# A change to a kernel

A Trainium2 kernel in raw Bass. Each change is traced through the code before it is run; then its result is given, and at the end why.

## The inputs

From the reference program:

~~~python
D_MODEL = 1024
BATCH = 1
SEQ = 256
DEPTH = 1
A_HEADS = 8
A_HEAD_DIM = 64
A_WIDTH = A_HEADS * A_HEAD_DIM
MOBA_BLOCK = 256
MOBA_TOPK = 3
MOBA_Q_CHUNK = 32
B_HEADS = 8
B_NOPE = 64
B_ROPE = 32
B_V = 64
B_WIDTH = B_HEADS * B_V
Q_LORA = 256
KV_LORA = 128
MLA_Q_BLOCK = 128
PEER_HEADS = 8
PEER_NKEYS = 128
PEER_EXPERTS = PEER_NKEYS * PEER_NKEYS
PEER_HALF = 128
PEER_QDIM = 2 * PEER_HALF
PEER_TOPK = 16
PEER_TOKEN_CHUNK = 128
ROPE_THETA = 10000.0
RMS_EPS = 1e-6
IN_WIDTHS = (A_WIDTH, A_WIDTH, A_WIDTH, Q_LORA, KV_LORA, B_ROPE, D_MODEL, D_MODEL)
IN_TOTAL = 3 * A_WIDTH + Q_LORA + KV_LORA + B_ROPE + 2 * D_MODEL
DEPTH_2 = 2
PLE_DIM = 256
N_EVEN = (DEPTH_2 + 1) // 2
N_ODD = DEPTH_2 // 2
A_WIDTH_2 = D_MODEL // 2
A_GROUPS = 4
A_GROUP_DIM = A_WIDTH_2 // A_GROUPS
A_CHUNK = 128
B_HEADS_2 = 4
B_HEAD_DIM = (D_MODEL // 2) // B_HEADS_2
B_WIDTH_2 = B_HEADS_2 * B_HEAD_DIM
B_CONV = 4
B_CHUNK = 64
C_HEADS = 8
C_HEAD_DIM = D_MODEL // (2 * C_HEADS)
Q_BLOCK = 128
def setup_inputs(seed=0):
    out = dict(first_inputs(seed))
    for name, value in second_inputs(seed + 1).items():
        if name != "x":
            out[name + "_2"] = value
    return out
def setup_inputs(seed=0):
    import zlib
    import numpy as np
    out = dict(_drawn_inputs(seed))
    spreads = {}
    factors = {'mix_norm_g': 7.725,
     'q_norm_g': 8.0,
     'kv_norm_g': 8.0,
     'ffn_norm_g': 26.08,
     'gmlp_v_gain_2': 3.643,
     'gdn_a_log_2': 3.092,
     'attn_q_gain_2': 2.991,
     'attn_k_gain_2': 3.301,
     'diff_lambda_2': 5.582,
     'ln_ple_2': 5.002}
    for name, (base, spread) in spreads.items():
        noise = np.random.default_rng([zlib.crc32(name.encode()), seed]).standard_normal(out[name].shape)
        drawn = base * np.exp(spread * noise) if base else spread * noise
        out[name] = __import__('jax').numpy.asarray(drawn.astype(out[name].dtype))
    for name, factor in factors.items():
        out[name] = (out[name] * factor).astype(out[name].dtype)
    return out
~~~

## The kernel

This version passes the check below. Parts that the changes do not touch are left out, as marked.

~~~python
from contextlib import ExitStack
import math
import numpy as np
import concourse.bass as bass
from concourse import mybir
F32 = mybir.dt.float32
F32R = mybir.dt.float32r
BF16 = mybir.dt.bfloat16
U32 = mybir.dt.uint32
I32 = mybir.dt.int32
ACT = mybir.ActivationFunctionType
ALU = mybir.AluOpType
AX_X = mybir.AxisListType.X
P = 128
SEQ, D = 256, 1024
NT = SEQ // P
KD = D // P
# ... lines 18 to 31 left out
D_FF = 4 * D
PLE = 256
LAM_INIT = 0.8 - 0.6 * math.exp(-0.3)
RING = 4
# ... lines 36 to 38 left out
T_START, T_QUERY, T_EXPERTS, T_EVEN, T_MLP, T_PLE, T_ODD = 0, 1, 2, 3, (4, 7), (5, 8), 6
# ... lines 40 to 57 left out
def chunk_plan():
# ... lines 59 to 62 left out
    def cols(name, src, blocks):
        first[name] = len(plan)
        plan.extend((src, "col", n, 0, D) for n in blocks)
    rows("qk", "w_in", range(KD), 0, 1024)
    rows("vc", "w_in", range(KD), 1024, VC_W)
    rows("ga", "w_in", range(KD), 1024 + VC_W, 1024)
    rows("gb", "w_in", range(KD), 2048 + VC_W, 1024)
# ... lines 70 to 73 left out
    rows("wout", "w_out", range(KD), 0, D)
# ... lines 75 to 77 left out
    rows("zba", "w_in_e", range(KD), 2560, 520)
    cols("qkv_e", "w_qkv_e", range(12))
    rows("uv", "w_in_e", range(KD), 0, 1024)
    rows("out_e", "w_out_e", range(KD), 0, D)
    for layer in range(2):
        if layer:
            for n, name in enumerate(("q1", "k1", "v1")):
                rows(name, "w_qkv_o", range(KD), n * D, D)
            rows("out_o", "w_out_o", range(KD), 0, D)
        first[f"mlp{layer}"] = len(plan)
        for f in range(D_FF // P + 1):
            if f < D_FF // P:
                plan.append((f"w_mlp1_{layer}", "col", f, 0, D))
# ... lines 91 to 93 left out
        rows(f"gate{layer}", f"w_gate_{layer}", range(KD), 0, D)
    return plan, first
PLAN, FIRST = chunk_plan()
# ... lines 97 to 148 left out
                          ("lam_exp", 1), ("qk_root", 2), ("o1_ss", 4)]),
    **share("small_dve", [("angles", 1), ("cn", 1), ("rope_a", 1), ("cT", 3), ("rope_q", 1),
                          ("rope_k", 1), ("rope_b", 2), ("y", 4), ("best", 1), ("picks", 1),
                          ("x_final", 4), ("sp", 2), ("g_ready", 1), ("k_map", 1),
                          ("q_map", 1), ("kb_map", 1), ("kd_factor", 1), ("y0", 1), ("oc", 2), ("lam_dots", 2),
                          ("o1", 2)]),
    **share("small_pool", [("l2_r", 1), ("v_mean", 1), ("vb", 1), ("v_r", 1), ("gv", 1), ("kd", 1),
                           ("dec_q", 1), ("zg", 1), ("o_r", 2),
                           ("o1_r", 4)]),
    **share("small_pe", [("gcT", 2), ("gcrow", 2), ("mix", 2)]),
}
def program(nc, ins, out):
    ctx = ExitStack()
    with ctx:
        base = -(-nc.sbuf_base // 32) * 32
        def at(name, offset, shape, dtype=F32):
            return nc.alloc_sbuf_tensor_at(name, shape, dtype, offset=base + offset)
        sems = {}
        def sem(name):
            name = SHARED.get(name, (name, 0))[0]
            if name not in sems:
                sems[name] = ctx.enter_context(nc.semaphore(name))
            return sems[name]
        def upto(name, value):
            return value + SHARED.get(name, (name, 0))[1]
        KB = 1024
        BIG, HT, MISC = 48 * KB, 176 * KB, 192 * KB
        w_raw = at("w_raw", 0, [P, RING, 1024])
        w_hi = at("w_hi", 16 * KB, [P, RING, 1024], F32R)
# ... lines 178 to 183 stand in the diff
            t = at(name, misc_at[0], shape, dtype)
            misc_at[0] += -(-size // 32) * 32
            return t
        ident = small("ident", [P, P])
        iota_row = small("iota_row", [P, P])
        cols = small("cols", [P, C_ALL])
        GT_AT = misc_at[0]
        gT = small("gT", [P, SEQ])
        small("spare", [P, SEQ])
        i1T = small("i1T", [P, SEQ], BF16)
        i2T = small("i2T", [P, SEQ], BF16)
        HOT2 = misc_at[0]
        hot2 = small("hot2", [P, 2, 4, NKEYS])
        IS1 = misc_at[0]
        small("spare1", [P, SEQ])
        HOT1 = misc_at[0]
        hot1 = small("hot1", [P, 2, 4, NKEYS])
        small("spare2", [P, SEQ])
        W0_hi = at("W0_hi", HOT2, [P, 2, SEQ], F32R)
        W0_lo = at("W0_lo", HOT1, [P, 2, SEQ], F32R)
        causal = at("causal", GT_AT, [P, 3 * P])
        causal1 = at("causal1", HOT2 + 2 * KB, [P, 3 * P])
        WST = at("WST", HOT2, [P, M_G, P])
        masks = at("masks", GT_AT, [P, 6, P])
        ones = at("ones", HOT2 + 3 * KB + KB // 2, [P, P])
        dist = at("dist", IS1, [P, 3 * P])
        ss = small("ss", [P, 2, 2])
# ... lines 211 to 231 left out
        def big(name, kb, shape, dtype=F32):
            assert kb * KB + 4 * int(np.prod(shape[1:])) <= 128 * KB, name
            return at(name, BIG + int(kb * KB), shape, dtype)
# ... lines 235 to 277 left out
        W_hi = at("W_hi", HT, [P, 4, SEQ], F32R)
        W_lo = at("W_lo", HT + 12 * KB, [P, 4, SEQ], F32R)
        XB = at("XB", HT + 4 * KB, [P, NT, D])
        rows = big("rows", 0, [P, R_ALL])
        hq_hi = big("hq_hi", 0, [P, KD, SEQ], F32R)
        hq_lo = big("hq_lo", 8, [P, KD, SEQ], F32R)
# ... lines 284 to 307 left out
        N4T = big("N4T", 9, [P, NT, G_H, P])
        N8 = big("N8", 13, [P, NT, G_H, P])
        YI = big("YI", 17, [P, NT, G_H, P])
        YIT = big("YIT", 93, [P, NT, G_H, P])
        L1T = big("L1T", 105, [P, NT, G_H, P])
        P1 = big("P1", 109, [P, NT, G_H, P])
        L2T = big("L2T", 113, [P, NT, G_H, P])
        P2 = big("P2", 9, [P, NT, G_H, P])
        Ut = big("Ut", 45, [P, NT, G_H, P])
        wT = big("wT", 57, [P, NT, G_H, P])
        qkT = big("qkT", 13, [P, NT, G_H, P])
        Vn = big("Vn", 113, [P, NT, G_H, P])
        St = big("St", 117, [P, G_H, P])
        Ot = big("Ot", 17, [P, NT, G_H, P])
        DG = big("DG", 105, [P, NT, G_H, P])
        OC = big("OC", 37, [P, NT, D])
        decATm = big("decATm", 113, [P, NT, G_H, P])
        Q1 = big("Q1", 9, [P, NT, D])
        K1 = big("K1", 17, [P, NT, D])
        V1 = big("V1", 25, [P, NT, D])
        QKT = big("QKT", 33, [P, 16, SEQ])
        ALIBI = big("ALIBI", 49, [P, C_H, 3 * P])
        S1 = big("S1", 61, [P, 2, 3 * P])
        PR1 = big("PR1", 64, [P, 4, 3 * P])
        PT1 = big("PT1", 70, [P, 2, 3 * P])
        O1 = big("O1", 73, [P, NT, D])
        SQ = big("SQ", 81, [P, NT, D])
# ... lines 335 to 340 stand in the diff
        p_lo = big("p_lo", 45, [P, 2, SEQ], F32R)
        GT = big("GT", 89, [P, NT, D])
        G2 = big("G2", 81, [P, NT, D])
        x_dram = ins["x"].rearrange("(t p) d -> p t d", p=P)
        out_dram = out.rearrange("(t p) d -> p t d", p=P)
        x_spill = nc.dram_tensor("x_spill", [P, NT * D], F32).ap()
        acc = [ctx.enter_context(nc.psum_tensor(f"acc{i}", [P, 512], F32)) for i in range(4)]
        col = [ctx.enter_context(nc.psum_tensor(f"col{i}", [P, 512], F32)) for i in range(2)]
        mb = [ctx.enter_context(nc.psum_tensor(f"mb{i}", [P, 512], F32)) for i in range(2)]
        norm_banks = [col[0], col[1], mb[0], mb[1]]
        def banks_of(turn):
            return acc if turn == T_EXPERTS else norm_banks
        def gain_of(turn, k):
            n = 8 * GAINS.index(TURNS[turn]) + k
            return cols[:, n:n + 1]
        def have_rstd(eng, which, t=NT - 1):
            eng.wait_ge(sem("rstd"), NT * which + t + 1)
        iota_ps = acc[0][:, 0:P]
        first_ps = acc[0][:, P:P + SEQ]
        index_ps = acc[1]
        is_ps = acc[1]
        gelu_ps = [acc[2], acc[3]]
        block = ctx.enter_context(nc.Block())
        def src_of(j):
            name, kind, b, c0, width = PLAN[j]
            if kind == "col":
                return ins[name][b]
# ... lines 368 to 383 left out
        def acc_full(eng, g, bank):
            if bank < 3:
                eng.wait_ge(sem("acc_full"), 3 * GROUPS.index(g) + bank + 1)
            else:
                used(eng, last_of[g])
        def used(eng, j, i=0):
            eng.wait_ge(sem(f"used{j % RING}"), upto(f"used{j % RING}", j // RING + i + 1))
        @block.sync
        def _(sp):
            sp.dma_start(X[:, 0, :], x_dram[:, 0, :]).then_inc(sem("x0_in"), 16)
            sp.dma_start(cols[:, :], ins["cols"]).then_inc(sem("cols_in"), 16)
            def load(j, src=None, i=0):
                s = j % RING
                use = j // RING + i
                if j >= RING:
# ... lines 399 to 401 left out
                sp.dma_start(w_raw[:, s, 0:width], src_of(j) if src is None else src).then_inc(
                    sem(f"raw{s}"), 16)
            j = 0
            while j < len(PLAN):
                if j == RING:
# ... lines 407 to 413 left out
                if j == FIRST["zba"]:
                    used(sp, V0 + 1)
# ... lines 416 to 422 left out
                if j in LOOPS:
                    with sp.Fori(0, LOOPS[j]) as i:
                        for q in range(4):
                            name, kind, b = PLAN[j + q][:3]
                            n = i * (PLAN[j + 4 + q][2] - b) + b
                            src = ins[name][n] if kind == "col" else ins[name][bass.ds(n * P, P), :]
# ... lines 429 to 440 left out
        def _(pe):
            mm = nc.tensor.matmul
            def chunk_in(j, i=0):
                pe.wait_ge(sem(f"hi{j % RING}"), upto(f"hi{j % RING}", j // RING + i + 1))
                pe.wait_ge(sem(f"lo{j % RING}"), upto(f"lo{j % RING}", j // RING + i + 1))
            def row_chunk(j, i, hi, lo, first, last, freed=None, second_half=None):
                s = j % RING
                chunk_in(j, i)
                for t in range(NT):
                    if t and second_half:
                        second_half()
                    for n, (a, b) in enumerate(splits_of(j)):
# ... lines 453 to 455 left out
                        mm(o, hi(t), w_hi[:, s, a:b], start=first, stop=False)
                        mm(o, hi(t), w_lo[:, s, a:b], start=False, stop=False)
                        m = mm(o, lo(t), w_hi[:, s, a:b], start=False, stop=last)
                        if last and 2 * t + n < 3:
                            m.then_inc(sem("acc_full"), 1)
                m.then_inc(sem(f"used{s}"), 1)
            def row_group(g, freed, hi=None, lo=None, blocks=None, norm=None, before=None,
                          stream=None):
                j0 = FIRST[g]
                hi = hi or (lambda k: lambda t: hT_hi[:, k, t * P:(t + 1) * P])
                lo = lo or (lambda k: lambda t: hT_lo[:, k, t * P:(t + 1) * P])
                count = last_of[g] - j0 + 1
                for k in range(count):
                    b = k if blocks is None else blocks[k]
                    if norm is not None:
                        block_in(norm, k)
                    if stream and b % 2 == 0:
                        pe.wait_ge(sem(stream + "_E"), upto(stream + "_E", b // 2 + 1))
                    if before and k == before[0]:
                        before[1]()
                    row_chunk(j0 + k, 0, hi(b), lo(b), k == 0, k == count - 1, freed)
            def col_chunk(j, i, bank, norm=None, hi=hT_hi, lo=hT_lo):
                s = j % RING
                chunk_in(j, i)
                wh = w_hi[:, s, :].rearrange("p (k n) -> p k n", k=KD)
                wl = w_lo[:, s, :].rearrange("p (k n) -> p k n", k=KD)
                o = col[bank][:, 0:SEQ]
                for k in range(KD):
                    if norm is not None:
                        block_in(norm, k)
# ... lines 486 to 491 stand in the diff
                    k = 2 * b + kk
                    m = pe.transpose(banks_of(turn)[b][:, kk * SEQ + t * P:kk * SEQ + (t + 1) * P],
                                     src[:, t, k * P:(k + 1) * P], ident[:, :])
                if t == NT - 1:
                    m.then_inc(sem("xnT"), 1)
            def raw_T(turn, ev):
                for t in range(NT):
                    for b in range(4):
                        if b % 2 == 0:
                            pe.wait_ge(sem(ev), upto(ev, 2 * t + b // 2 + 1))
                        turn_part(turn, X, t, b)
            def block_in(norm, k):
                pe.wait_ge(sem("hT"), KD * norm + max(k, 1) + 1)
            def fills(name, banks, n0=0):
                for b, parts in enumerate(banks):
                    if b + n0 >= 2:
                        pe.wait_ge(sem(name + "_E"), upto(name + "_E", b + n0 - 1))
                    for c, src in parts:
                        rows_, n = src.shape[1], src.shape[0]
                        m = pe.transpose(mb[b % 2][0:rows_, c:c + n], src, ident[:, :])
                    m.then_inc(sem(name + "_T"), 1)
            pe.wait_ge(sem("ident"), 2)
            for b in range(4):
                for t in range(NT):
                    if b == 0:
                        pe.wait_ge(sem("x1_in" if t else "x0_in"), 16)
                    turn_part(T_START, X, t, b)
            row_group("qk", None, norm=T_START)
# ... lines 520 to 552 left out
            def scores(u):
# ... lines 554 to 556 left out
                mm(col[u % 2][:, 0:P], q[:, 0:P], k[:, 0:P], start=True, stop=True)
                mm(col[u % 2][:, P:3 * P], q[:, P:2 * P], k, start=True, stop=True).then_inc(
# ... lines 559 to 566 left out
            def values(u, pt, v, o, done):
                mm(o(0), pt[:, 0:P], v(0), start=True, stop=True)
                mm(o(1), pt[:, P:2 * P], v(0), start=True, stop=False)
                mm(o(1), pt[:, 2 * P:3 * P], v(1), start=False, stop=True).then_inc(sem(done), 1)
# ... lines 571 to 602 left out
            for n in range(16):
# ... lines 604 to 610 left out
                col_chunk(FIRST["query"] + n, 0, n % 2, norm=T_QUERY if n == 0 else None,
# ... lines 612 to 614 left out
            for t in range(NT):
                for b in range(4):
# ... lines 617 to 619 left out
                    for q in range(4):
                        n = 4 * b + q
                        m = mm(mb[f % 2][:, q * P:(q + 1) * P], QPT[:, n, t * P:(t + 1) * P],
                               KST[:, n, :], start=True, stop=True)
                    m.then_inc(sem("scT"), 1)
            def u_chunk(q, r):
# ... lines 626 to 628 left out
                col_chunk(U0 + q, r, q % 2)
            def gates(s):
# ... lines 631 to 633 left out
                for t in range(QUAD):
                    m = mm(mb[s % 2][:, t * P:(t + 1) * P], hot2[:, s % 2, t, :],
# ... lines 636 to 648 left out
            block_in(T_EXPERTS, KD - 1)
# ... lines 650 to 672 left out
            row_group("zba", "ev_v", norm=T_EVEN)
            pe.wait_ge(sem("ones"), 1)
            pe.wait_ge(sem("r_diag"), 1)
            for t in range(NT):
                m = mm(mb[0][:, t * P:(t + 1) * P], ones[:, :], RD[:, t, :], start=True, stop=True)
            m.then_inc(sem("r_row"), 1)
            for n in range(12):
                if n >= 2:
                    pe.wait_ge(sem("conv"), n - 1)
                col_chunk(FIRST["qkv_e"] + n, 0, n % 2)
# ... lines 683 to 689 left out
            for t in range(NT):
                if t == 0:
                    pe.wait_ge(sem("g_ready"), upto("g_ready", 1))
                mm(mb[t][:, 0:G_H], masks[:, 2, :], stat[:, 16 + 4 * t:20 + 4 * t], start=True,
                   stop=True).then_inc(sem("gcT"), 1)
            for t in range(NT):
# ... lines 696 to 698 left out
                mm(acc[t][:, :], ones[:, :], DG[:, t, :, :].rearrange("p h f -> p (h f)"),
# ... lines 700 to 718 left out
            def out_chunk(k):
                row_chunk(FIRST["out_e"] + k, 0, lambda t: hT_hi[:, k, t * P:(t + 1) * P],
                          lambda t: hT_lo[:, k, t * P:(t + 1) * P], k == 0, k == KD - 1)
# ... lines 722 to 724 left out
            for s, (result, lhsT, rhs, need) in enumerate(SOLVE):
                if s == 4:
                    pe.wait_ge(sem("y0"), upto("y0", 1))
                if s == MIX_AT:
                    pe.wait_ge(sem("gv"), upto("gv", 1))
                    pe.wait_ge(sem("wst"), 1)
                    for t in range(NT):
                        for g in range(M_G):
                            m = mm(mb[t][:, g * P:(g + 1) * P], WST[:, g, :],
# ... lines 734 to 741 left out
                for t in range(NT):
# ... lines 743 to 749 left out
                    for h in range(G_H):
                        m = mm((acc + col)[n % 6][:, h * P:(h + 1) * P], maps[lhsT][:, t, h, :],
# ... lines 752 to 758 left out
            for c in range(SEQ // G_CH):
                t, r0 = c // 2, G_CH * (c % 2)
                r = slice(r0, r0 + G_CH)
                if c:
                    pe.wait_ge(sem("state"), c)
                    pe.wait_ge(sem("o_E"), c)
                    for h in range(G_H):
                        m = mm(col[0][r, h * P:(h + 1) * P], wT[:, t, h, r], St[:, h, :],
                               start=True, stop=True)
                    m.then_inc(sem("wS"), 1)
                    for h in range(G_H):
                        mm(col[1][r, h * P:(h + 1) * P], qdT[:, t, h, r], St[:, h, :],
                           start=h == 0, stop=False, skip_group_check=True)
                pe.wait_ge(sem("v_new"), c + 1)
                if c < SEQ // G_CH - 1:
                    for h in range(G_H):
                        m = mm(mb[c % 2][:, h * P:(h + 1) * P], KDt[r, t, h, :], Vn[r, t, h, :],
                               start=True, stop=True)
                    m.then_inc(sem("dS"), 1)
                for h in range(G_H):
                    m = mm(col[1][r, h * P:(h + 1) * P], qkT[r, t, h, r], Vn[r, t, h, :],
                           start=c == 0 and h == 0, stop=True, skip_group_check=True)
                m.then_inc(sem("o_T"), 1)
                out_chunk(c)
            pe.wait_ge(sem("oc"), upto("oc", 2))
            fills("oc", oc_blocks(1), n0=2)
            for k in range(KD // 2, KD):
                if k % 2 == 0:
                    pe.wait_ge(sem("oc_E"), upto("oc_E", k // 2 + 1))
                out_chunk(k)
            def mlp(layer, freed):
                j0 = FIRST[f"mlp{layer}"]
                f0 = layer * D_FF // P
                def w1_bank(j):
                    return ((j - j0 + 1) // 2) % 2
                def w2_slot(j):
                    return ((j - j0 - 2) // 2) % 2 if j != last_of[f"mlp{layer}"] else 1
# ... lines 796 to 802 stand in the diff
                    row_chunk(j, i, lambda t: H_hi[:, slot, t * P:(t + 1) * P],
                              lambda t: H_lo[:, slot, t * P:(t + 1) * P], first, last,
                              freed if first else None)
                first_product(0, j0, 0)
                first_product(1, j0 + 1, 0)
                second_product(0, j0 + 2, 0, True, False)
                j = j0 + MLP_SKIP
                with pe.Fori(0, MLP_ROUNDS) as r:
                    first_product(2 * r + 2, j, r)
                    second_product(2 * r + 1, j + 1, r, False, False)
                    first_product(2 * r + 3, j + 2, r)
                    second_product(2 * r + 2, j + 3, r, False, False)
                second_product(D_FF // P - 1, last_of[f"mlp{layer}"], 0, False, True)
            def gated_projection(layer):
                turn = T_PLE[layer]
                pe.wait_ge(sem("p_split"), layer + 1)
                row_group(f"ple{layer}", f"ev_mlp{layer}",
                          lambda k: lambda t: p_hi[:, k, t * P:(t + 1) * P],
                          lambda k: lambda t: p_lo[:, k, t * P:(t + 1) * P],
                          before=(1, lambda: raw_T(turn, f"ev_mlp{layer}")))
                row_group(f"gate{layer}", f"ev_ple{layer}", norm=turn)
            raw_T(T_MLP[0], "ev_out_e")
            mlp(0, "ev_out_e")
            gated_projection(0)
            raw_T(T_ODD, "x_ple0")
            row_group("q1", "ev_gate0", norm=T_ODD)
            row_group("k1", "ev_q1")
            row_group("v1", "ev_k1")
# ... lines 831 to 836 left out
            def scores1(w):
# ... lines 838 to 841 left out
                mm(col[w % 2][:, 0:P], q[:, 0:P], k[:, 0:P], start=True, stop=True)
                mm(col[w % 2][:, P:3 * P], q[:, P:2 * P], k, start=True, stop=True).then_inc(
# ... lines 844 to 865 left out
            raw_T(T_MLP[1], "ev_out_o")
# ... lines 867 to 869 left out
        def _(act):
# ... lines 871 to 876 left out
            def split(j, i=0):
                s = j % RING
                act.wait_ge(sem(f"raw{s}"), upto(f"raw{s}", (j // RING + 1 + i) * 16))
                if j >= RING:
                    used(act, j - RING, i)
                w = PLAN[j][4] if j < len(PLAN) else D
                f(w_hi[:, s, 0:w], w_raw[:, s, 0:w], ACT.Copy).then_inc(sem(f"hi{s}"), 1)
# ... lines 884 to 888 left out
            def norm(n, name):
# ... lines 890 to 895 left out
            def turned(turn, dst=hT_hi, first=None):
                for k in range(KD):
                    if k % 2 == 0:
                        act.wait_ge(sem("xnT"), 4 * turn + k // 2 + 1)
                    f(dst[:, k, :], banks_of(turn)[k // 2][:, (k % 2) * SEQ:(k % 2 + 1) * SEQ],
                      ACT.Copy, scale=gain_of(turn, k)).then_inc(sem("hT_hi"), 1)
# ... lines 902 to 912 left out
            def stream_hi(name, fills=range(4)):
                for b in fills:
                    act.wait_ge(sem(name + "_T"), upto(name + "_T", b + 1))
                    f(hT_hi[:, 2 * b:2 * b + 2, :].rearrange("p k s -> p (k s)"), mb[b % 2][:, :],
                      ACT.Copy).then_inc(sem(name + "_H"), 1)
# ... lines 918 to 947 left out
            for b in range(4):
                act.wait_ge(sem("qa_T"), upto("qa_T", b + 1))
                f(QTA[:, 2 * b:2 * b + 2, :].rearrange("p a s -> p (a s)"), mb[b % 2][:, :],
                  ACT.Copy).then_inc(sem("qa_E"), 1)
            for b in range(1, 8, 2):
                act.wait_ge(sem("qb_T"), upto("qb_T", b + 1))
                f(QTB[0:B_DK, 2 * b:2 * b + 2, :].rearrange("p a s -> p (a s)"), mb[1][0:B_DK, :],
                  ACT.Copy).then_inc(sem("qb_A"), 1)
            def copy_probs(u, dst, full, free, n, signal):
# ... lines 957 to 959 left out
                f(dst[:, n % 2, :], mb[n % 2][:, 0:3 * P], ACT.Copy).then_inc(sem(signal), 1)
# ... lines 961 to 977 left out
            norm(1, "ev_wout")
            turned(T_QUERY, hq_hi)
            have_rstd(act, R_QUERY)
            f(XN[:, 1, :], X[:, 1, :], ACT.Copy, scale=rstd[:, 1:2]).then_inc(sem("xn1"), 1)
            for n in range(16):
# ... lines 983 to 985 left out
                used(act, FIRST["query"] + n)
                f(QPT[:, n, :], col[n % 2][:, 0:SEQ], ACT.Copy).then_inc(sem("qp"), 1)
            for b in range(8):
                act.wait_ge(sem("scT"), b + 1)
                f(SC[:, b // 4, 4 * (b % 4):4 * (b % 4) + 4, :].rearrange("p a n -> p (a n)"),
                  mb[b % 2][:, :], ACT.Copy, scale=rstd[:, b // 4:b // 4 + 1]).then_inc(sem("sc"), 1)
            def u_chunk(q, r):
                split(U0 + q + AHEAD, r)
                used(act, U0 + q, r)
                f(act_e[:, r * 4 + q, :], col[q % 2][:, 0:SEQ], ACT.Gelu).then_inc(sem("gelu"), 1)
            def u_chunk_gated(s):
                n, known = HALF + s, QUAD * (s + 1)
                split(U0 + n + AHEAD)
                used(act, U0 + n)
                if s >= 2:
                    act.wait_ge(sem("u_gated"), s - 1)
                x = f(gelu_ps[s % 2][:, 0:known], col[n % 2][:, 0:known], ACT.Gelu)
                if known < SEQ:
                    x = f(act_e[:, n, known:SEQ], col[n % 2][:, known:SEQ], ACT.Gelu)
# ... lines 1005 to 1017 left out
            def first_hi(q):
                f(W0_hi[:, q, :], act_e[:, q, :], ACT.Copy).then_inc(sem("W_hi"), 1)
# ... lines 1020 to 1023 left out
            def gated_hi(r, q):
                c = 4 * r + q % 4 if q < 4 else 4 * (r + 1) + q % 4
                q, n = q % 4, r if q < 4 else r + 1
                if not (isinstance(c, int) and c < 4):
                    used(act, V0 + q, n - 1)
                f(W_hi[:, q, :], act_e[:, c, :], ACT.Copy).then_inc(sem("W_hi"), 1)
# ... lines 1030 to 1040 left out
            norm(2, "ev_v")
            turned(T_EVEN)
            split_to(FIRST["zba"] + 5)
            norm(3, "x_final")
            split_to(FIRST["qkv_e"] + 3)
            act.wait_ge(sem("r12"), 1)
            for t in range(NT):
# ... lines 1048 to 1051 left out
                f(stat[:, 8 * t:8 * t + 8], acc[2 * t + 1][:, 0:8], ACT.Copy,
# ... lines 1053 to 1106 left out
            def times_egc(dst, src, ready, name):
                act.wait_ge(sem(ready), upto(ready, 1))
                for t in range(NT):
                    for h in range(G_H):
                        x = f(dst[:, t, h, :], src[:, t, h, :], ACT.Copy,
# ... lines 1112 to 1114 left out
            for n in range(1, 8, 2):
                act.wait_ge(sem("fT_T"), upto("fT_T", n + 1))
                f(fT[:, n % 4, n // 4, :, :].rearrange("p h d -> p (h d)"), mb[1][:, :],
                  ACT.Copy).then_inc(sem("fT_A"), 1)
            times_egc(KBE, KBt, "kb_map", "kbe")
            plain = {"N2": N2, "N2T": N2T, "N4": N4, "N4T": N4T, "N8": N8, "P1": P1, "P2": P2,
                     "u": Ut, "wT": wT}
            for s, (result, _, _, _) in enumerate(SOLVE):
                if s == GMLP_T_AT:
                    stream_hi("oc", range(2))
                if result == "u":
                    split_to(FIRST["out_e"] + 4)
                for t in range(NT):
                    if result in PLAIN:
                        n = NT * s + t
                        act.wait_ge(sem("sv"), n + 1)
                        f(plain[result][:, t, :, :].rearrange("p h f -> p (h f)"),
                          (acc + col)[n % 6][:, :], ACT.Copy).then_inc(sem("sv_A"), 1)
            for t in range(NT):
                split_to(FIRST["out_e"] + (6 if t == 0 else KD))
                act.wait_ge(sem("o_E"), 2 * t + 2)
                for h in range(G_H):
                    x = f(decA[:, t, h, :], Ot[:, t, h, :], ACT.Square, scale=G_DK ** -0.5,
                          accum_out=stat[:, 4 * t + h:4 * t + h + 1])
                x.then_inc(sem("o_ss"), 1)
            stream_hi("oc", range(2, 4))
            def mlp(layer):
                j0 = FIRST[f"mlp{layer}"]
                f0 = layer * D_FF // P
                def relu2(blk, j, i, s):
# ... lines 1145 to 1150 stand in the diff
                split_to(j0 + 4)
                relu2(0, j0, 0, 0)
                split_to(j0 + 5)
                relu2(1, j0 + 1, 0, 1)
                split_to(j0 + MLP_SKIP + AHEAD)
                j = j0 + MLP_SKIP
                with act.Fori(0, MLP_ROUNDS) as r:
                    for q in range(4):
                        split(j + q + AHEAD, r)
                        if q % 2 == 0:
                            relu2(2 * r + 2 + q // 2, j + q, r, (q // 2) % 2)
                done[0] = j + 4 * MLP_ROUNDS + AHEAD
            def gated_projection(layer):
                split_to(FIRST[f"ple{layer}"] + 3)
                norm(5 + 3 * layer, f"ev_mlp{layer}")
                turned(T_PLE[layer])
                split_to(FIRST[f"gate{layer}"] + KD + 3)
                evacuate(f"gate{layer}", halves(GT), ACT.Sigmoid, f"ev_gate{layer}", R_PLE[layer])
            def per_layer_in(layer):
                nc.scalar.dma_start(p_raw[:, :, :], ins["p"][layer]).then_inc(sem("p_in"), 16)
            split_to(FIRST["mlp0"] + 3)
            norm(4, "ev_out_e")
            per_layer_in(0)
            turned(T_MLP[0])
            mlp(0)
            gated_projection(0)
            split_to(FIRST["q1"] + 3)
            norm(6, "x_ple0")
# ... lines 1179 to 1213 left out
            norm(7, "ev_out_o")
            per_layer_in(1)
            turned(T_MLP[1])
# ... lines 1217 to 1220 left out
        def _(pool):
# ... lines 1222 to 1240 left out
            def rest(j, i=0):
                s = j % RING
                pool.wait_ge(sem(f"hi{s}"), upto(f"hi{s}", j // RING + 1 + i))
                if j >= RING:
                    used(pool, j - RING, i)
                w = PLAN[j][4]
                g.tensor_tensor(w_lo[:, s, 0:w], w_raw[:, s, 0:w], w_hi[:, s, 0:w].bitcast(F32),
                                ALU.subtract).then_inc(sem(f"lo{s}"), 1)
            def block_masks():
                pool.wait_ge(sem("gate"), STEPS)
                used(pool, V0 + 1)
# ... lines 1252 to 1284 left out
            def row_rstd():
                for t in range(NT):
                    r = slice(t, t + 1)
                    pool.wait_ge(sem("ss"), 4 * norms[0] + 2 * t + 2)
                    then(g.tensor_tensor(ms[:, r], ss[:, t, 0:1], ss[:, t, 1:2], ALU.add), "ms")
                    then(g.tensor_scalar(ms[:, r], ms[:, r], EPS, None, ALU.add), "ms")
# ... lines 1291 to 1297 left out
            def delta_and_gmlp_maps():
# ... lines 1299 to 1306 left out
                then(g.tensor_scalar(gvar[:, :], gvar[:, :], 1.0 / P, EPS, ALU.mult, ALU.add),
# ... lines 1308 to 1310 left out
                for t in range(NT):
                    for m in range(M_G):
                        i = 4 * t + m
                        x = UV[:, t, 512 + m * P:512 + (m + 1) * P]
                        last = g.tensor_scalar(x, x, gsum[:, i:i + 1], gvar[:, i:i + 1], ALU.add,
# ... lines 1316 to 1335 left out
            while j < len(PLAN):
# ... lines 1337 to 1361 left out
                if j == FIRST["out_e"]:
                    pool.wait_ge(sem("l2_ss"), upto("l2_ss", 1))
                    then(g.tensor_scalar(sq16[:, :], sq16[:, :], EPS, None, ALU.add), "pool")
# ... lines 1365 to 1368 left out
                if j == FIRST["out_o"] + 4:
                    for n in range(2 * NT):
                        r = sq16[:, 4 * n:4 * n + 4]
                        pool.wait_ge(sem("o1_ss"), upto("o1_ss", n + 1))
                        then(g.tensor_scalar(r, r, EPS, None, ALU.add), "pool")
# ... lines 1374 to 1376 left out
                if j in (FIRST["out_e"] + 6, FIRST["mlp0"]):
# ... lines 1378 to 1380 left out
                    then(g.tensor_scalar(r, r, EPS, None, ALU.add), "pool")
# ... lines 1382 to 1385 left out
        def _(dve):
# ... lines 1387 to 1404 left out
            def turned(turn, hi=hT_hi, lo=hT_lo, first=None):
                for k in range(KD):
                    if k % 2 == 0:
                        dve.wait_ge(sem("hT_hi"), KD * turn + k + 2)
                    v.scalar_tensor_tensor(
# ... lines 1410 to 1412 left out
                        op0=ALU.mult, op1=ALU.subtract).then_inc(sem("hT"), 1)
                    if first and k == 1:
                        first()
            def stream_T(name, fills=range(4)):
                for b in fills:
                    dve.wait_ge(sem(name + "_H"), upto(name + "_H", b + 1))
                    k = slice(2 * b, 2 * b + 2)
                    v.tensor_tensor(hT_lo[:, k, :].rearrange("p k s -> p (k s)"), mb[b % 2][:, :],
                                    hT_hi[:, k, :].bitcast(F32).rearrange("p k s -> p (k s)"),
# ... lines 1422 to 1427 left out
            def evac(g, dst, which=None):
                if which is not None:
                    have_rstd(dve, which)
                for t, n, a in banks(g):
                    o = dst(t, n)
                    if which is None:
# ... lines 1434 to 1439 left out
            def residual(g, old=X):
                for t, n, a in banks(g):
                    c = slice(n * 512, (n + 1) * 512)
                    if g.startswith("mlp"):
                        x = v.scalar_tensor_tensor(out=X[:, t, c], in0=a[:, :], scalar=rsq[:, t:t + 1],
                                                   in1=old[:, t, c], op0=ALU.mult, op1=ALU.add)
                    else:
                        x = v.tensor_tensor(X[:, t, c], a[:, :], old[:, t, c], ALU.add)
# ... lines 1448 to 1453 left out
            def first_lo():
                dve.wait_ge(sem("hi0"), 1)
                v.tensor_tensor(w_lo[:, 0, :], w_raw[:, 0, :], w_hi[:, 0, :].bitcast(F32),
# ... lines 1457 to 1465 left out
            for ph in range(2):
                then(v.tensor_scalar(ang_k[:, :, ph, :], ang[:, :, ph, :], 1 / (2 * math.pi),
                                     0.25 * ph, ALU.mult, ALU.add))
            then(v.tensor_scalar(ang_k[:, :, :, :], ang_k[:, :, :, :], ROUND, None, ALU.add))
# ... lines 1470 to 1472 left out
            for turn in TURN:
                then(v.scalar_tensor_tensor(out=a_flat, in0=k_flat, scalar=-turn, in1=a_flat,
                                            op0=ALU.mult, op1=ALU.add))
            then(v.tensor_scalar(ang[:, :, 1, :], ang[:, :, 1, :], math.pi / 2, None, ALU.add))
# ... lines 1477 to 1487 left out
            def rotate(dst1, dst2, x1, x2, shape, axis, f0, f1, tmp, name):
                cos, sin = (ang[:, :, ph, f0:f1] if axis is None else
                            over(ang[:, :, ph, f0:f1], shape, axis) for ph in (1, 0))
# ... lines 1491 to 1494 left out
                then(v.tensor_tensor(dst2, tmp[2], tmp[3], ALU.add), name)
# ... lines 1496 to 1524 left out
            def masked(dst, src, mask, top, scale, name):
                for t, (a, b) in enumerate(((0, P), (P, 3 * P))):
                    i = v.tensor_tensor_reduce(dst[:, a:b], src[:, a:b], mask[:, a:b], 1.0, LOWEST,
                                               ALU.add, ALU.max, top[:, t:t + 1])
# ... lines 1529 to 1542 left out
            for u in range(A_H + B_H):
# ... lines 1544 to 1546 left out
                masked(Sm[:, u % 2, :], col[u % 2], causal, mx[:, u, :],
# ... lines 1548 to 1555 left out
            for t, n, a in banks("br_b"):
# ... lines 1557 to 1560 left out
                go(v.tensor_tensor(M[:, t, c], M[:, t, c], M2[:, t, c], ALU.add), "merged")
# ... lines 1562 to 1567 left out
            gf = cols[:, 8 * GAINS.index("final"):8 * GAINS.index("final") + KD]
            ge = cols[:, 8 * GAINS.index("ln_e"):8 * GAINS.index("ln_e") + KD]
# ... lines 1570 to 1579 left out
            dve.wait_ge(sem("hT"), KD * (T_EXPERTS + 1))
# ... lines 1581 to 1592 left out
            for t in range(NT):
                for h in range(PE_H):
                    then(v.tensor_tensor(tk_c[:, :].rearrange("p (a b) -> p a b", a=TOPK),
                                         over(first[:, t, h, :], [P, TOPK, TOPK], 2),
                                         over(tk_v[:, t, 2 * h + 1, :], [P, TOPK, TOPK], 1),
                                         ALU.add))
# ... lines 1599 to 1603 left out
            for m in range(2):
                for t in range(NT):
# ... lines 1606 to 1613 left out
                    then(v.tensor_reduce(tk_sel[:, m, t, :, :].rearrange("p h k -> p (h k)"), e,
                                         AX_X, ALU.add))
# ... lines 1616 to 1620 left out
            then(v.tensor_reduce(stat[:, 16:32], bv, AX_X, ALU.add))
# ... lines 1622 to 1674 left out
            def weight_lo(j, i):
                s = j % RING
                dve.wait_ge(sem(f"hi{s}"), upto(f"hi{s}", j // RING + 1 + i))
                used(dve, j - RING, i)
                v.tensor_tensor(w_lo[:, s, :], w_raw[:, s, :], w_hi[:, s, :].bitcast(F32),
# ... lines 1680 to 1711 left out
            for n in range(12):
                if n == 2:
                    dve.wait_ge(sem("ev_zba"), upto("ev_zba", 4))
                    then(v.tensor_tensor(th(sp_x), ba[:, :, 4:8],
                                         over(rows[:, R_DT:R_DT + 4], [P, NT, 4], 1), ALU.add))
                    then(v.scalar_tensor_tensor(out=sp_e, in0=sp_x, scalar=-1.0, in1=sp_x,
                                                op0=ALU.mult, op1=ALU.min), "sp")
                if n == 4:
                    dve.wait_ge(sem("sp_exp"), upto("sp_exp", 1))
                    then(v.tensor_scalar(sp_u, sp_e, 1.0, None, ALU.add), "sp")
# ... lines 1722 to 1727 left out
                if n == 7:
                    dve.wait_ge(sem("sp_ln"), upto("sp_ln", 1))
                    then(v.tensor_tensor(r, r, sp_l, ALU.mult))
                    then(v.tensor_tensor(r, r, low, ALU.add))
                    then(v.scalar_tensor_tensor(out=r, in0=sp_x, scalar=0.0, in1=r, op0=ALU.max,
                                                op1=ALU.add))
# ... lines 1734 to 1737 left out
                used(dve, FIRST["qkv_e"] + n)
                y, x = QKVF[:, n, :], col[n % 2]
# ... lines 1740 to 1742 left out
                for back in range(1, 4):
                    then(v.scalar_tensor_tensor(out=y[:, back:], in0=x[:, 0:SEQ - back],
                                                scalar=tap[3 - back], in1=y[:, back:], op0=ALU.mult,
                                                op1=ALU.add), "conv" if back == 3 else "dve")
# ... lines 1747 to 1788 left out
            for s, (result, _, _, _) in enumerate(SOLVE):
                if s == MIX_AT + 1:
                    dve.wait_ge(sem("kd"), upto("kd", 1))
                    for t in range(NT):
                        dve.wait_ge(sem("mix"), upto("mix", t + 1))
                        for g in range(M_G):
                            c = slice(g * P, (g + 1) * P)
                            x = v.scalar_tensor_tensor(out=OC[:, t, c], in0=mb[t][:, c],
                                                       scalar=cols[:, C_BS + g:C_BS + g + 1],
                                                       in1=UV[:, t, c], op0=ALU.add, op1=ALU.mult)
                    then(x, "oc")
                if s == 2:
                    for y, n1 in ((YI, N1), (YIT, N1T)):
                        i = v.tensor_tensor(groups(y), over(ident[:, :], [P, 8, P], 1), groups(n1),
                                            ALU.subtract)
                        if y is YI:
# ... lines 1805 to 1813 left out
                for t in range(NT):
                    n = NT * s + t
                    dve.wait_ge(sem("sv"), n + 1)
                    src = (acc + col)[n % 6][:, :].rearrange("p (h f) -> p h f", h=4)
# ... lines 1818 to 1825 left out
                    else:
# ... lines 1827 to 1831 left out
                        if result.endswith("+"):
                            then(v.tensor_tensor(four(y, t), src, four(y, t), ALU.add), "sv_E")
# ... lines 1834 to 1846 left out
            for c in range(SEQ // G_CH):
                t, rr = c // 2, slice(G_CH * (c % 2), G_CH * (c % 2) + G_CH)
                if c:
                    dve.wait_ge(sem("wS"), c)
                    then(v.tensor_tensor(Vn[rr, t, :, :], Ut[rr, t, :, :],
                                         col[0][rr, :].rearrange("p (h f) -> p h f", h=4),
                                         ALU.subtract), "v_new")
                else:
                    then(v.tensor_copy(Vn[rr, t, :, :], Ut[rr, t, :, :]), "v_new")
                if c < SEQ // G_CH - 1:
                    dve.wait_ge(sem("dS"), c + 1)
                    if c:
                        for h in range(G_H):
                            g = 8 * t + 4 * (c % 2) + h
                            then(v.scalar_tensor_tensor(
                                out=St[:, h, :], in0=St[:, h, :], scalar=gl[:, g:g + 1],
                                in1=mb[c % 2][:, h * P:(h + 1) * P], op0=ALU.mult, op1=ALU.add),
                                "state" if h == G_H - 1 else "dve")
                    else:
                        then(v.tensor_copy(St[:, :, :].rearrange("p h f -> p (h f)"), mb[0][:, :]),
                             "state")
                dve.wait_ge(sem("o_T"), c + 1)
                then(v.tensor_copy(Ot[rr, t, :, :],
                                   col[1][rr, :].rearrange("p (h f) -> p h f", h=4)), "o_E")
                if c == 2:
                    head_norm(0)
            head_norm(1)
            stream_T("oc", range(2, 4))
            residual("out_e")
            def mlp(layer):
# ... lines 1877 to 1882 stand in the diff
                    v.tensor_tensor(H_lo[:, s, :], H_q[:, s, :], H_hi[:, s, :].bitcast(F32),
                                    ALU.subtract).then_inc(sem("H"), 1)
                squares(0, 0)
                squares(1, 1)
                dve.wait_ge(sem("p_in"), 16 * (layer + 1))
                hi_lo(p_hi[:, :, :], p_lo[:, :, :], p_raw[:, :, :], "p_split")
                with dve.Fori(0, MLP_ROUNDS) as r:
                    for s in range(2):
                        used(dve, j0 + 2 + 2 * s, r)
                        squares(2 * r + 2 + s, s)
                dve.wait_ge(sem("rsq"), layer + 1)
                residual(f"mlp{layer}")
            def gated_projection(layer):
                turned(T_PLE[layer])
                evac(f"ple{layer}", half(G2))
                for b in range(5):
                    if b < 4:
                        dve.wait_ge(sem(f"ev_gate{layer}"), upto(f"ev_gate{layer}", b + 1))
                        t, c = b // 2, slice((b % 2) * 512, (b % 2 + 1) * 512)
                        go(v.tensor_tensor(G2[:, t, c], G2[:, t, c], GT[:, t, c], ALU.mult))
                    if b:
                        dve.wait_ge(sem("dve"), counts["dve"] - (b < 4))
                        t, c = (b - 1) // 2, slice(((b - 1) % 2) * 512, ((b - 1) % 2 + 1) * 512)
                        v.tensor_tensor(X[:, t, c], X[:, t, c], G2[:, t, c], ALU.add).then_inc(
                            sem(f"x_ple{layer}"), 1)
            turned(T_MLP[0])
            mlp(0)
# ... lines 1910 to 1913 left out
            for h in range(C_H):
                then(v.scalar_tensor_tensor(out=ALIBI[:, h, :], in0=dist[:, :],
                                            scalar=-2.0 ** (-8.0 * (h + 1) / C_H), in1=causal1[:, :],
                                            op0=ALU.mult, op1=ALU.add))
            for n in range(2):
                lam = [rows[:, R_LAM + 64 * (2 * n + i):R_LAM + 64 * (2 * n + i + 1)]
                       for i in range(2)]
                then(v.tensor_tensor_reduce(SQ[:, 0, 0:64], lam[0], lam[1], 1.0, 0.0, ALU.mult,
                                            ALU.add, stat[:, n:n + 1]), "lam_dots")
            for m, (g, src, gain) in enumerate((("q1", Q1, R_QG), ("k1", K1, R_KG))):
# ... lines 1924 to 1927 left out
                then(v.tensor_reduce(sq32[:, :], y, AX_X, ALU.add), "qk_ss")
# ... lines 1929 to 1936 left out
            then(v.tensor_scalar(stat[:, 4:5], stat[:, 2:3], stat[:, 3:4], LAM_INIT, ALU.subtract,
                                 ALU.add))
# ... lines 1939 to 1941 left out
            def masked1(w):
# ... lines 1943 to 1945 left out
                masked(S1[:, w % 2, :], col[w % 2], ALIBI[:, w // 2, :], mx1[:, w, :], 1.0,
# ... lines 1947 to 1987 left out
            turned(T_MLP[1])
# ... lines 1989 to 2050 left out
~~~

## The check

Each version is built for the chip and then run in the instruction-level simulator with its race detector on. The run must end, and the outputs must be finite and agree with the reference within bounds. A version can fail by a data race, a semaphore race, a deadlock, NaN or inf, wrong values, a read of memory that it has not written, or a refusal by the build. The simulator fills memory that was never written with NaN and refuses most reads of bytes that still belong to an earlier tile.

## Change 1, to the kernel above

~~~diff
--- before.py
+++ after.py
@@ -178,6 +178,7 @@
         w_lo = at("w_lo", 32 * KB, [P, RING, 1024], F32R)
         hT_hi = at("hT_hi", HT, [P, KD, SEQ], F32R)
         hT_lo = at("hT_lo", HT + 8 * KB, [P, KD, SEQ], F32R)
+        hT_both = at("hT_both", HT, [P, 2, KD, SEQ], F32R)
         misc_at = [MISC]
         def small(name, shape, dtype=F32):
             size = (2 if dtype == BF16 else 4) * int(np.prod(shape[1:]))
@@ -335,6 +336,7 @@
         H_hi = big("H_hi", 33, [P, 2, SEQ], F32R)
         H_lo = big("H_lo", 35, [P, 2, SEQ], F32R)
         H_r = big("H_r", 37, [P, 2, SEQ])
+        H_b = big("H_b", 47, [P, 2, SEQ])
         H_q = big("H_q", 39, [P, 2, SEQ])
         p_raw = big("p_raw", 41, [P, 2, SEQ])
         p_hi = big("p_hi", 43, [P, 2, SEQ], F32R)
@@ -486,6 +488,20 @@
                     mm(o, wh[:, k, :], hi[:, k, :], start=k == 0, stop=False)
                     mm(o, wh[:, k, :], lo[:, k, :], start=False, stop=False)
                     m = mm(o, wl[:, k, :], hi[:, k, :], start=False, stop=k == KD - 1)
+                m.then_inc(sem(f"used{s}"), 1)
+            def wide_chunk(j, i, bank, norm=None):
+                s = j % RING
+                chunk_in(j, i)
+                wh = w_hi[:, s, :].rearrange("p (k n) -> p k n", k=KD)
+                wl = w_lo[:, s, :].rearrange("p (k n) -> p k n", k=KD)
+                both = col[bank][:, :].rearrange("p (a s) -> p a s", a=2)
+                for k in range(KD):
+                    if norm is not None:
+                        block_in(norm, k)
+                    mm(both, wh[:, k, :], hT_both[:, :, k, :], start=k == 0, stop=k == KD - 1,
+                       skip_group_check=True)
+                    m = mm(both[:, 0, :], wl[:, k, :], hT_hi[:, k, :], start=False,
+                           stop=k == KD - 1, skip_group_check=True)
                 m.then_inc(sem(f"used{s}"), 1)
             def turn_part(turn, src, t, b):
                 for kk in range(2):
@@ -796,7 +812,7 @@
                 def first_product(f, j, i):
                     if not (isinstance(f, int) and f < 2):
                         pe.wait_ge(sem("relu"), f - 1 + f0)
-                    col_chunk(j, i, w1_bank(j), norm=T_MLP[layer] if j == j0 else None)
+                    wide_chunk(j, i, w1_bank(j), norm=T_MLP[layer] if j == j0 else None)
                 def second_product(f, j, i, first, last):
                     pe.wait_ge(sem("H"), f + 1 + f0)
                     slot = w2_slot(j)
@@ -1145,6 +1161,8 @@
                     used(act, j, i)
                     if layer or not (isinstance(blk, int) and blk < 2):
                         act.wait_ge(sem("H"), blk - 1 + f0)
+                    f(H_b[:, s, :], col[s][:, SEQ:2 * SEQ], ACT.Copy).then_inc(sem("H_b"), 1)
+                    act.wait_ge(sem("H_sum"), blk + 1 + f0)
                     f(H_r[:, s, :], col[s][:, 0:SEQ], ACT.Relu).then_inc(sem("relu"), 1)
                     act.wait_ge(sem("relu"), blk + 1 + f0)
                     f(H_q[:, s, :], H_r[:, s, :], ACT.Square).then_inc(sem("square"), 1)
@@ -1877,6 +1895,9 @@
                 j0 = FIRST[f"mlp{layer}"]
                 f0 = layer * D_FF // P
                 def squares(blk, s):
+                    dve.wait_ge(sem("H_b"), blk + 1 + f0)
+                    v.tensor_tensor(col[s][:, 0:SEQ], col[s][:, 0:SEQ], H_b[:, s, :],
+                                    ALU.add).then_inc(sem("H_sum"), 1)
                     dve.wait_ge(sem("square"), blk + 1 + f0)
                     v.tensor_copy(H_hi[:, s, :], H_q[:, s, :]).then_inc(sem("H_hi"), 1)
                     dve.wait_ge(sem("H_hi"), blk + 1 + f0)
~~~

### Trace

1. Hunks in order.
 - SBUF: adds `hT_both` at `HT`, `[P, 2, KD, SEQ]` F32R, a second name over the `hT_hi`/`hT_lo` bytes.
 - SBUF: adds `H_b` at big offset 47 KB, `[P, 2, SEQ]` F32.
 - PE: adds `wide_chunk`, which reads `w_hi`, `w_lo`, `hT_both`, `hT_hi`, writes all 512 columns of `col[bank]`, and increments `used{s}`.
 - PE: `first_product` calls `wide_chunk` instead of `col_chunk`.
 - ACT: `relu2` copies `col[s][:, SEQ:2*SEQ]` to `H_b`, increments `H_b`, and waits for `H_sum`.
 - DVE: `squares` waits for `H_b`, adds `H_b` into `col[s][:, 0:SEQ]`, and increments `H_sum`.

2. Does `hT_both` cover exactly the two operands? `hT_hi` takes 8*256*4 = 8192 bytes per partition, and `hT_lo` starts at `HT + 8 * KB`. Index a=0 is therefore hi and a=1 is lo, and block k sits at the same offset inside each half. The end is 176 + 16 = 192 KB, which is `MISC`, so nothing beyond is touched. Closed for addresses.

3. Who writes the bytes of `hT_both`? ACT writes `hT_hi` in `turned` and increments `hT_hi`. DVE writes the lo half after waiting on that and increments `hT`. No instruction writes under the name `hT_both`. The bytes are written before PE reads them: `block_in` waits for `hT >= KD*norm + max(k,1) + 1`, so block k's lo is finished, and its hi was finished earlier. Both writers use F32R outputs (`dst=hT_hi`, `lo=hT_lo`). A builder check that follows tensor names instead of addresses cannot be judged from the printed lines and stays a residual risk.

4. Does `H_b` collide with anything? Its size is 2*256*4 = 2 KB, so it spans 47 to 49 KB. `p_lo` spans 45 to 47. `ALIBI` starts at 49. `Ut` (45 to 49) and `QKT` (33 to 49) do overlap it.
 `Ut` is last read by DVE for `Vn`, before that chunk's `v_new`, and PE's `o_T` and DVE's `o_E` follow. ACT waits for `o_E` up to 4 before any MLP. `QKT` belongs to the odd layer, between the MLPs. ACT writes `H_b` in layer 1 only after `norm(7, "ev_out_o")` and a `used` of the layer-1 chunk, which PE issues after the odd attention. Layer 0's `H_b` reads precede the DVE residual, on which `q1` depends through `x_ple0`. The listed buffers close.

5. Is the wide matmul legal? The moving operand is `[P, 2, 256]`, 512 columns, and the output is 512 fp32 in a 2 KiB bank. The Trainium skill puts the limit at 512 columns and one bank. The output is a split view of a contiguous bank, and the shapes match. Both inputs are F32R. The partition dimension is the first dimension only. Closed.

6. Is the accumulation right? At k=0 the wide matmul has `start=True`: it clears the bank's bits and overwrites all 512 columns, setting their bits. The next one has `start=False` on columns 0:256, where bits are set, so it adds. For k=1..7 both matmuls add. The left half becomes wh*hi + wl*hi and the right half wh*lo. Their sum is the three products of the old `col_chunk`. The Trainium skill's PSUM page says that a matmul without `first_mm` adds where the bit is set, which is what k=1 to 7 need. `stop` is set on the wide matmul of k=7 and then again on the narrow one; `skip_group_check` is given on both, and the skill says that `last_mm` has no observable effect. Closed.

7. Does the wider write destroy transposed blocks that were not yet consumed? `norm_banks[0]` is `col[0]`: it holds block 0 in 0:256 and block 1 in 256:512. `w1_bank(j0)` = (1//2)%2 = 0, so the first matmul hits `col[0]`, now also the second half. Its wait is `max(0,1)+1 = 2` counts beyond `KD*norm`, so blocks 0 and 1 have both been read by ACT and DVE. `col[1]` is first written by chunk j0+1, bank (2//2)%2 = 1, after all eight blocks were awaited. Closed by `max(k, 1)`.

8. Run ACT, DVE and PE on blocks 0 and 1 of layer 0. PE fills `col[0]`; `used(act, j, i)` passes. ACT copies the right half, `H_b` = 1, then waits for `H_sum >= 1`. DVE in `squares(0, 0)` waits for `H_b >= 1`, adds, `H_sum` = 1, then waits for `square >= 1`. ACT does Relu, then Square, and DVE continues to `H_hi` and `H`. Block 1 repeats with values 2. DVE reads what PE wrote through ACT's `used` wait followed by the `H_b` increment, so that access is ordered.

9. Can the loop lock up, since ACT now waits for DVE, and DVE waits with `used(dve, j0 + 2 + 2 * s, r)` before `squares`? At r=0, block 2: DVE needs chunk j0+2, second product 0. PE order is first 0, first 1, second 0, first 2, second 1, first 3, second 2. Second 0 needs `H >= 1`, already supplied, and precedes first 2. Block 3: DVE needs chunk j0+4, second 1, which precedes first 3.
 Generally `squares(f)` needs second f-2, and PE issues that before first f. First f needs `relu >= f-1`, that is block f-2, whose addition needs second f-4, also earlier. A middle trip r=7 has blocks 16 and 17, needing second 14 and 15; first 16 and 17 need relu of 14 and 15. The last blocks, 30 and 31, need second 28 and 29. ACT's weight splits wait on chunks by PE order, and its new wait sits after its own `used(act, j, i)`, so every chunk DVE needs is already earlier on PE. `AHEAD` is not printed, but those splits stand where they did and nothing new waits on a later chunk. No cycle appears.

10. Are reuses ordered? PE refills `col[s]` for block f after `relu >= f-1+f0`; Relu of block f-2 follows `H_sum` of f-2, which follows the DVE addition and the copy of the right half. So neither half is in use and the bank has one engine at a time: ACT copy, DVE add, ACT Relu, PE. ACT rewrites `H_b[:, s, :]` for block f after having waited for `H_sum >= f-1+f0`, which covers the DVE read of f-2. After the last block, `raw_T` waits for `ev_mlp`, from a DVE residual after all of it. Closed.

11. Are the counts right in layer 1? `f0 = 1*4096//128 = 32`. Each layer makes 2 + 2*`MLP_ROUNDS` increments, 32 when the rounds are 15, consistent with the existing `square` waits. Block 0 then waits for `H_b` 33 and `H_sum` 33, while 32 remain from layer 0. Each semaphore has one incrementing engine and is never cleared, so no ambiguous wait arises.

12. Are the new engine instructions legal? ACT reads PSUM and writes SBUF. DVE takes one PSUM and one SBUF input and writes PSUM in fp32, which the Trainium skill allows. The add is in place with identical ranges. DVE's next read of a new result is by another engine, behind `H_sum`. All start at partition 0.

13. Two semaphores are added. The skill gives 256 per core; `SHARED` folds many names, but the full list is left out, so the total cannot be formed. Risk noted only.

14. Weighing: arithmetic, bank ownership, loop order and reuse all close. The riskiest new access is the DVE in-place add on `col[s]`, closed by `H_b` before it and `act.wait_ge(sem("H_sum"), ...)` after it. What remains is the alias name and the semaphore total, neither shown to fail. The forecast is a pass.

Verdict before the run: it passes the check (chance of passing: 80 in 100).

### Result

The version read memory that it had not written, or went out of bounds.

~~~text
RuntimeError: Attempt to read data for sbuf tensor hT_both_54 (id: 11) accessed memory that's potentially conflicting with
  - hT_hi_52 (line 165, 
~~~

## Trying a fix

Step 3 left this open. The message refuses a read under `hT_both_54` (id 11) because bytes belong to `hT_hi_52`, listed with line 165: `wide_chunk` reads the alias, nothing writes it. One allocation must own the writes; slices named `hT_hi` and `hT_lo` keep every writer and the wide matmul.

~~~diff
--- before.py
+++ after.py
@@ -177,7 +177,7 @@
         w_hi = at("w_hi", 16 * KB, [P, RING, 1024], F32R)
         w_lo = at("w_lo", 32 * KB, [P, RING, 1024], F32R)
-        hT_hi = at("hT_hi", HT, [P, KD, SEQ], F32R)
-        hT_lo = at("hT_lo", HT + 8 * KB, [P, KD, SEQ], F32R)
         hT_both = at("hT_both", HT, [P, 2, KD, SEQ], F32R)
+        hT_hi = hT_both[:, 0, :, :]
+        hT_lo = hT_both[:, 1, :, :]
         misc_at = [MISC]
         def small(name, shape, dtype=F32):
~~~

Both halves are now written and read through one tensor, at the same addresses, and the printed uses only slice, rearrange or bitcast, which access patterns allow. No space or count changes. The risks are a left-out line that needs a whole tensor, and a checker that treats the two-part read as one span. A fault in the DVE add on `col[s]` could also have been hidden. A pass is likelier than not. Chance of passing: 80 in 100.

The patched version passed the check.

The run confirms that one allocation under `hT_both`, with `hT_hi` and `hT_lo` as slices of it, cures the fault for the check; the patched version was not run on a chip. Addresses, matmuls and waits stay as they were, and nothing of the change is given up. The patch therefore only quiets the check: the engines read and write the same bytes in the same order as before it. The three risks in the forecast, a left-out line that needs a whole tensor, a checker that treats the two-part read as one span and a hidden fault in the DVE add, did not show.

## Why change 1 failed

The rule comes from the check's own text: most reads of bytes that still belong to an earlier tile are refused, and the matmul's read is one of these. Ownership here goes by the allocation that was written through, not by the address. Before the change, `col_chunk` read `hi[:, k, :]` and `lo[:, k, :]` through the same `hT_hi` and `hT_lo` that `turned` writes, so reader and writer agreed.

A chip reads addresses, and `block_in` waits for the hi and lo writes of the block being read, so the wide read would get the intended bytes there (not run).

On a chip. Only the checker objects to this; by the code and the pages no harm to the result on a chip follows (not run).

The trace in hindsight. Step 3 asked the deciding question, found that "No instruction writes under the name `hT_both`", and then answered by address: "The bytes are written before PE reads them". It put the name question aside as a "residual risk" of a builder check. The rule was already printed under "The check", and it belongs to the simulator. Separate `at(...)` calls for `hT_hi`, `hT_lo` and `hT_both`, with writes only through the first two, were enough to forecast the refusal. Printed overlays of the kernel, such as `W0_hi` and `W_hi`, are written under their own names in `first_hi` and `gated_hi`.

Step 14 then named the DVE add, which it held to be closed, as the riskiest new access, although the alias read was still open. The patched version keeps that add and passes. The address arithmetic of step 2 and the wait in step 7 hold, but neither settles which allocation owns the bytes.

To carry over. When a change reads existing SBUF bytes through a second allocation over them, check that the bytes are written through that very allocation before the first read; otherwise this simulator refuses most such reads, a matmul's among them, even where addresses and waits are right.
